# A change to a kernel

A Trainium2 kernel in Tile for eight cores. Each change is traced through the code before it is run; then its result is given, and at the end why.

## The inputs

From the reference program:

~~~python
D_MODEL = 1024
BATCH = 1
SEQ = 256
DEPTH = 1
HEAD_DIM = 64
MOBA_HEADS = 8
SB_HEADS = 8
MOBA_WIDTH = MOBA_HEADS * HEAD_DIM
SB_WIDTH = SB_HEADS * HEAD_DIM
MOBA_BLOCK = 256
MOBA_TOPK = 3
MOBA_Q_CHUNK = 16
SB_Q_BLOCK = 128
MEM_TOKENS = 256
X_HEADS = 4
X_HEAD_DIM = 128
X_WIDTH = X_HEADS * X_HEAD_DIM
D_FF = 4 * D_MODEL
IN_COLS = 3 * MOBA_WIDTH + 3 * SB_WIDTH + 2 * D_MODEL
RMS_EPS = 1e-6
NEG = -1e30
kernel_name = "hybrid_moba_stickbreak_gated_block"
_drawn_inputs = setup_float32
def setup_float32(seed: int = 0) -> dict:
    key = jax.random.key(0)
    ks = jax.random.split(key, 20)
    def w(k, shape, fan_in):
        return jax.random.normal(k, shape, jnp.float32) * (fan_in ** -0.5)
    def gain(k, shape):
        return 1.0 + 0.02 * jax.random.normal(k, shape, jnp.float32)
    L = DEPTH
    return {
        "x": jax.random.normal(ks[0], (BATCH, SEQ, D_MODEL), jnp.float32),
        "mem": jax.random.normal(ks[1], (BATCH, MEM_TOKENS, D_MODEL), jnp.float32),
        "g_mix": gain(ks[2], (L, D_MODEL)),
        "w_in": w(ks[3], (L, D_MODEL, IN_COLS), D_MODEL),
        "w_br_moba": w(ks[4], (L, MOBA_WIDTH, D_MODEL), MOBA_WIDTH),
        "w_br_sb": w(ks[5], (L, SB_WIDTH, D_MODEL), SB_WIDTH),
        "w_out": w(ks[6], (L, D_MODEL, D_MODEL), D_MODEL),
        "g_cross": gain(ks[7], (L, D_MODEL)),
        "g_mem": gain(ks[8], (L, D_MODEL)),
        "w_xq": w(ks[9], (L, D_MODEL, X_WIDTH), D_MODEL),
        "w_xkv": w(ks[10], (L, D_MODEL, 2 * X_WIDTH), D_MODEL),
        "w_xo": w(ks[11], (L, X_WIDTH, D_MODEL), X_WIDTH),
        "g_mlp": gain(ks[12], (L, D_MODEL)),
        "w_up": w(ks[13], (L, D_MODEL, D_FF), D_MODEL),
        "w_down": w(ks[14], (L, D_FF, D_MODEL), D_FF),
        "g_final": gain(ks[15], (D_MODEL,)),
    }
def setup_float32(seed=0):
    import zlib
    import numpy as np
    out = dict(_drawn_inputs(seed))
    spreads = {}
    factors = {'g_mix': 5.273, 'g_cross': 8.0, 'g_mem': 8.0, 'g_mlp': 9.989, 'g_final': 8.056}
    for name, (base, spread) in spreads.items():
        noise = np.random.default_rng([zlib.crc32(name.encode()), seed]).standard_normal(out[name].shape)
        drawn = base * np.exp(spread * noise) if base else spread * noise
        out[name] = __import__('jax').numpy.asarray(drawn.astype(out[name].dtype))
    for name, factor in factors.items():
        out[name] = (out[name] * factor).astype(out[name].dtype)
    return out
def setup_inputs():
    return {k: jnp.asarray(v).astype(jnp.bfloat16) for k, v in setup_float32(0).items()}
~~~

## The kernel

This version passes the check below.

~~~python
from concourse import mybir, bass
from concourse import masks
from concourse.libnrt import PhysicalAddress, get_dma_mask_from_physical, logical_to_physical_core_id
BF = mybir.dt.bfloat16
F16 = mybir.dt.float16
F32 = mybir.dt.float32
ACT = mybir.ActivationFunctionType
OP = mybir.AluOpType
AX = mybir.AxisListType
ALL8 = ("core_a", "core_b", "hbm")
GROUPS = [list(range(8))]
EPS = 1e-6
def input_shard_spec():
    return {
        "w_br_moba": (None, None, ALL8),
        "w_br_sb": (None, None, ALL8),
        "w_out": (None, ALL8, None),
        "w_xkv": (None, None, ALL8),
        "w_up": (None, None, ALL8),
        "w_down": (None, ALL8, None),
    }
def kernel(tc, ins, outs):
    nc = tc.nc
    out = outs[0]
    x_d, mem_d, w_in = ins["x"][0], ins["mem"][0], ins["w_in"][0]
    w_qkv = w_in[:, 0:3072].rearrange("(p k) (t j h c) -> p k t j h c", k=8, t=2, j=3, h=8)
    w_gate = w_in[:, 3072:5120].rearrange("(p k) (t s c) -> p k t s c", k=8, t=2, s=8)
    with tc.manual_schedule(), tc.sbuf_pool(name="sb", bufs=1) as sb, tc.psum_pool(name="ps", bufs=7) as psp, tc.psum_pool(name="pw", bufs=1) as pwp:
        def T(name, shape, dt):
            return sb.tile(shape, dt, name=name)
        def PS(name, shape, dt=F32):
            return psp.tile(shape, dt, name=name, tag="ps")
        e0 = T("e0", [128, 8, 256], F16)
        e1 = [T("e1a", [128, 8, 128], F16), T("e1b", [128, 8, 128], F16)]
        e2 = [T("e2a", [128, 8, 128], F16), T("e2b", [128, 8, 128], F16)]
        e4 = [T("e4a", [128, 8, 64], BF), T("e4b", [128, 8, 64], BF), T("e4c", [128, 8, 128], BF)]
        pieces = [(0, (0, 1, 2, 3)), (1, (0, 1, 2, 3)), (0, (4, 5, 6, 7)), (1, (4, 5, 6)), (1, (7,))]
        e5 = [T("e5" + "abcde"[n], [128, 8, 16 * len(cbs)], BF) for n, (h, cbs) in enumerate(pieces)]
        e6 = T("e6", [32, 8, 1024], BF)
        shared = [t[:] for t in [e0] + e1 + e2 + e4 + e5 + [e6]]
        with tc.collective(replica_groups=GROUPS, shared_outs=shared, sems=15) as cc:
            sem = cc.sems
            def gather(i, dst, src):
                n = cc.remote_dma_broadcast_einops(dst[:], src, remote_sem=sem[i], repeat="R p f -> S p R f")
                cc.wait_inc(sem[i], n, acquire=[dst[:]])
            def alltoall(i, dst, src):
                n = cc.remote_dma_broadcast_einops(dst[:], src, remote_sem=sem[i], rearrange="R p S f -> S p R f")
                cc.wait_inc(sem[i], n, acquire=[dst[:]])
            def after(dma, inst):
                tc.add_manual_dep(dma.ins, inst.ins.name, mybir.DependencyInfo(mybir.DependencyClass.Sync, mybir.DependencyReason.DATA))
            x_t = T("x_t", [128, 2, 1024], BF)
            xv = x_d.rearrange("(t p) d -> p t d", p=128)
            pid_s = nc.sync.partition_id()
            nc.scalar.dma_start(out=x_t[:, 0], in_=xv[:, 0])
            nc.scalar.dma_start(out=x_t[:, 1], in_=xv[:, 1])
            gmix = T("gmix", [128, 8], BF)
            nc.scalar.dma_start(out=gmix[:], in_=ins["g_mix"][0].rearrange("(p k) -> p k", k=8))
            nc.scalar.preload_act_table_set("natural_log_exp_and_others")
            wqk = [None, None]
            for t in (1, 0):
                wqk[t] = T("wqk%d" % t, [128, 8, 2, 64], BF)
                for j in range(2):
                    nc.sync.dma_start(out=wqk[t][:, :, j], in_=w_qkv[:, :, t, j, bass.ds(pid_s, 1), :].rearrange("p k a c -> p k (a c)"))
            wv = T("wv", [128, 8, 2, 64], BF)
            for t in (1, 0):
                nc.sync.dma_start(out=wv[:, :, t], in_=w_qkv[:, :, t, 2, bass.ds(pid_s, 1), :].rearrange("p k a c -> p k (a c)"))
            wg = T("wg", [128, 8, 2, 128], BF)
            for t in range(2):
                nc.sync.dma_start(out=wg[:, :, t], in_=w_gate[:, :, t, bass.ds(pid_s, 1), :].rearrange("p k a c -> p k (a c)"))
            mem_t = T("mem_t", [128, 2, 1024], BF)
            nc.sync.dma_start(out=mem_t[:, 0], in_=mem_d[0:128, :])
            nc.sync.dma_start(out=mem_t[:, 1], in_=mem_d[128:256, :])
            wbr = T("wbr", [128, 8, 128], BF)
            nc.sync.dma_start(out=wbr[0:64], in_=ins["w_br_moba"][0].rearrange("(s d) c -> d s c", d=64))
            nc.sync.dma_start(out=wbr[64:128], in_=ins["w_br_sb"][0].rearrange("(s d) c -> d s c", d=64))
            gmem = T("gmem", [128, 8], BF)
            nc.sync.dma_start(out=gmem[:], in_=ins["g_mem"][0].rearrange("(p k) -> p k", k=8))
            glr = T("glr", [24, 128], BF)
            nc.sync.dma_start(out=glr[0:8], in_=ins["g_cross"][0].rearrange("(k p) -> k p", p=128))
            nc.sync.dma_start(out=glr[8:16], in_=ins["g_mlp"][0].rearrange("(k p) -> k p", p=128))
            nc.sync.dma_start(out=glr[16:24], in_=ins["g_final"][0:1024].rearrange("(k p) -> k p", p=128))
            wo = T("wo", [128, 1024], BF)
            nc.sync.dma_start(out=wo[:, 0:256], in_=ins["w_out"][0][:, 0:256])
            nones = T("nones", [128, 128], BF)
            nc.vector.memset(nones[:], -1.0)
            wz = T("wz", [128, 512], BF)
            nc.vector.memset(wz[:], 0.0)
            idb = T("idb", [128, 128], BF)
            masks.make_identity(nc, idb[:])
            id2 = T("id2", [128, 2, 256], BF)
            nc.vector.memset(id2[:], 0.0)
            ones_m = T("ones_m", [128, 128], BF)
            nc.vector.memset(ones_m[:], 1.0 / 1024)
            ones_h = T("ones_h", [128, 128], F16)
            nc.vector.memset(ones_h[:], 1.0)
            epst = T("epst", [128, 1], F32)
            nc.vector.memset(epst[:], EPS)
            ngm = T("ngm", [128, 128], BF)
            nc.vector.memset(ngm[:], 0.0)
            slopes = T("slopes", [128, 8], F32)
            for h in range(8):
                nc.vector.memset(slopes[:, h:h + 1], 2.0 ** (-(h + 1)))
            nsuf = T("nsuf", [128, 128], BF)
            nc.gpsimd.affine_select(out=nsuf[:], in_=nones[:], pattern=[[-1, 128]], compare_op=OP.is_ge, fill=0.0, base=0, channel_multiplier=1)
            nc.gpsimd.affine_select(out=ngm[:], in_=ngm[:], pattern=[[1, 128]], compare_op=OP.is_gt, fill=-1e30, base=0, channel_multiplier=-1)
            ali = T("ali", [128, 384], F32)
            nc.gpsimd.iota(ali[:, 0:128], pattern=[[1, 128]], base=0, channel_multiplier=-1, allow_small_or_imprecise_dtypes=True)
            nc.gpsimd.iota(ali[:, 128:384], pattern=[[1, 256]], base=-128, channel_multiplier=-1, allow_small_or_imprecise_dtypes=True)
            nc.gpsimd.affine_select(out=ali[:, 0:128], in_=ali[:, 0:128], pattern=[[-1, 128]], compare_op=OP.is_ge, fill=-1e32, base=0, channel_multiplier=1)
            nc.gpsimd.affine_select(out=ali[:, 128:384], in_=ali[:, 128:384], pattern=[[-1, 256]], compare_op=OP.is_ge, fill=-1e32, base=128, channel_multiplier=1)
            pid_p = nc.gpsimd.partition_id()
            gmem_f = T("gmem_f", [128, 8], F32)
            slope = T("slope", [128, 1], F32)
            nc.gpsimd.tensor_copy(slope[:], slopes[:, bass.ds(pid_p, 1)])
            ali_b = T("ali_b", [128, 384], BF)
            nc.gpsimd.tensor_scalar(ali_b[:], ali[:], slope[:], None, op0=OP.mult)
            sel = T("sel", [128, 2, 32], BF)
            nc.gpsimd.tensor_copy(id2[:, 0, 0:128], idb[:])
            nc.gpsimd.tensor_copy(id2[:, 1, 128:256], idb[:])
            nc.gpsimd.tensor_copy(sel[:], id2[:].rearrange("p u (k e) -> p u k e", e=8)[:, :, :, bass.ds(pid_p, 1)].rearrange("p u k e -> p u (k e)"))
            nc.gpsimd.memset(e6[:].rearrange("p r j -> p (r j)").bitcast(F32), 0.0)
            warm = pwp.tile([128, 512], F32, name="warm", tag="pw")
            def keep_warm(n):
                for _ in range(n):
                    nc.tensor.matmul(warm[:], nones[:], wz[:], start=True, stop=True)
            keep_warm(5)
            idf = T("idf", [128, 128], F32)
            nc.vector.tensor_copy(idf[:], idb[:])
            dm16 = T("dm16", [128, 16], F32)
            nc.vector.tensor_reduce(dm16[:], idb[:].rearrange("p (c t) -> p t c", t=16), axis=AX.X, op=OP.add)
            idh = T("idh", [128, 128], F16)
            nc.vector.tensor_copy(idh[:], idb[:])
            gmix_f = T("gmix_f", [128, 8], F32)
            junk = T("junk", [128, 1024], F32)
            xss = T("xss", [128, 2], F32)
            rstd = T("rstd", [128, 2], F32)
            junk2 = T("junk2", [128, 1024], BF)
            nc.vector.scalar_tensor_tensor(junk2[:], x_t[:, 0], 1.0 / 1024, x_t[:, 0], OP.mult, OP.mult, accum_out=xss[:, 0:1])
            nc.vector.tensor_copy(gmix_f[:], gmix[:])
            nc.scalar.activation(junk[:], x_t[:, 1], ACT.Square, scale=1.0 / 32, accum_out=xss[:, 1:2])
            xg = T("xg", [128, 8, 256], F16)
            pts = [PS("pt", [128, 2, 256], BF) for _ in range(4)]
            for t in range(2):
                for k in range(8):
                    nc.tensor.transpose(pts[k // 2][:, k % 2, t * 128:t * 128 + 128], x_t[:, t, k::8], idb[:])
            def evac_x(k):
                if k >= 6:
                    nc.scalar.activation(xg[:, k], pts[k // 2][:, k % 2], ACT.Copy, scale=gmix_f[:, k:k + 1])
                else:
                    nc.vector.tensor_scalar(xg[:, k], pts[k // 2][:, k % 2], gmix_f[:, k:k + 1], None, op0=OP.mult)
            nc.scalar.activation(rstd[:], xss[:], ACT.Ln, bias=epst[:])
            nc.scalar.activation(rstd[:], rstd[:], ACT.Exp, scale=-0.5)
            for k in (0, 1, 2, 3, 6, 7):
                evac_x(k)
            for k in (4, 5):
                evac_x(k)
            keep_warm(1)
            zps = PS("zps", [128, 384])
            nc.tensor.matmul(zps[:, 0:128], idb[:], ngm[:], start=True, stop=True)
            nc.tensor.matmul(zps[:, 256:384], idb[:], ngm[:], start=False, stop=True, skip_group_check=True)
            rps = PS("rps", [128, 256])
            qkp = {}
            def qk_mm(t, ks, first):
                for k in ks:
                    nc.tensor.matmul(qkp[t][:], wqk[t][:, k].rearrange("p j c -> p (j c)"), xg[:, k], start=(first and k == ks[0]), stop=(k == 5))
            qkp[1] = PS("qkp", [128, 256])
            qk_mm(1, (0, 1, 2), True)
            for t in range(2):
                nc.tensor.matmul(rps[:, t * 128:t * 128 + 128], rstd[:, t:t + 1].to_broadcast([128, 128]), idf[:], start=True, stop=True)
            qk_mm(1, (3, 6, 7, 4, 5), False)
            rbc = T("rbc", [128, 256], F32)
            nc.scalar.copy(rbc[:], rps[:])
            qTs = [T("qTa", [128, 256], F32), T("qTb", [128, 256], F16)]
            kTs = [T("kTa", [128, 256], F32), T("kTb", [128, 256], F16)]
            for t in (1, 0):
                if t == 0:
                    qkp[t] = PS("qkp", [128, 256])
                    qk_mm(0, (0, 1, 2, 3, 6, 7, 4, 5), True)
                r0 = 64 * t
                nc.vector.scalar_tensor_tensor(qTs[t][r0:r0 + 64], qkp[t][0:64], 0.125, rbc[0:64], OP.mult, OP.mult)
                nc.vector.tensor_tensor(kTs[t][r0:r0 + 64], qkp[t][64:128], rbc[64:128], op=OP.mult)
            sps = [PS("sps", [128, 128]), PS("sps", [128, 256])]
            nc.tensor.matmul(sps[1][:], idb[:], ali_b[:, 128:384], start=True, stop=True)
            nc.tensor.matmul(sps[0][:], idb[:], ali_b[:, 0:128], start=True, stop=True)
            nc.tensor.matmul(zps[:, 0:256], kTs[1][64:128, 0:128], qTs[1][64:128, :], start=False, stop=True, skip_group_check=True)
            nc.tensor.matmul(zps[:, 256:384], kTs[1][64:128, 128:256], qTs[1][64:128, 128:256], start=False, stop=True, skip_group_check=True)
            vps = [PS("vps", [128, 128]) for _ in range(2)]
            def v_mm(t):
                for k in range(8):
                    nc.tensor.matmul(vps[t][:], xg[:, k, t * 128:t * 128 + 128], wv[:, k].rearrange("p t c -> p (t c)"), start=(k == 0), stop=(k == 7))
            v_mm(0)
            nc.tensor.matmul(sps[1][:], qTs[0][0:64, 128:256], kTs[0][0:64, :], start=False, stop=True, skip_group_check=True)
            nc.tensor.matmul(sps[0][:], qTs[0][0:64, 0:128], kTs[0][0:64, 0:128], start=False, stop=True, skip_group_check=True)
            az = T("az", [128, 384], F32)
            l_t = T("l_t", [128, 384], F16)
            r_hi = T("r_hi", [128, 384], BF)
            r_lo = T("r_lo", [128, 384], BF)
            nmx = T("nmx", [128, 2], F32)
            prc = T("prc", [128, 2], F32)
            psum_ = T("psum_", [128, 2], F32)
            p_t = T("p_t", [128, 384], F16)
            a_t = T("a_t", [128, 384], F16)
            v_t = T("v_t", [128, 2, 128], F16)
            tsl = (slice(0, 128), slice(128, 384))
            def suffix(lh, lo, rh):
                nc.tensor.matmul(zps[:, 0:384], lh[:], rh[:], start=False, stop=True, skip_group_check=True)
                nc.tensor.matmul(zps[:, 128:256], lo[:], rh[:, 256:384], start=False, stop=True, skip_group_check=True)
            def gate_mm(t, ks):
                for k in ks:
                    nc.tensor.matmul(gps[t][:], wg[:, k, t], xg[:, k], start=(k == 0), stop=(k == 7))
            r_f = T("r_f", [128, 384], F32)
            nc.scalar.activation(az[:], zps[:], ACT.Abs)
            nc.vector.tensor_scalar(r_f[:], zps[:], 0.0, None, op0=OP.max)
            nc.scalar.activation(az[:], az[:], ACT.Exp, scale=-1.0)
            nc.scalar.activation(l_t[:], az[:], ACT.Ln, bias=1.0)
            nc.vector.tensor_copy(r_hi[:], r_f[:])
            for t in (1, 0):
                nc.vector.tensor_reduce(nmx[:, t:t + 1], sps[t][:], axis=AX.X, op=OP.max, negate=True)
            nc.vector.tensor_tensor(r_lo[:], r_f[:], r_hi[:], op=OP.subtract)
            gps = [PS("gps", [128, 256]), PS("gps", [128, 256])]
            v_mm(1)
            suffix(nsuf, nones, r_hi)
            suffix(nsuf, nones, l_t)
            suffix(nsuf, nones, r_lo)
            nc.scalar.activation(v_t[:, 0], vps[0][:], ACT.Copy, scale=rstd[:, 0:1])
            for t in (1, 0):
                nc.scalar.activation(p_t[:, tsl[t]], sps[t][:], ACT.Exp, bias=nmx[:, t:t + 1], accum_out=psum_[:, t:t + 1])
                nc.vector.reciprocal(prc[:, t:t + 1], psum_[:, t:t + 1])
                nc.vector.tensor_scalar(p_t[:, tsl[t]], p_t[:, tsl[t]], prc[:, t:t + 1], None, op0=OP.mult)
            nc.scalar.activation(v_t[:, 1], vps[1][:], ACT.Copy, scale=rstd[:, 1:2])
            nc.scalar.activation(a_t[:], zps[:], ACT.Exp)
            mss = T("mss", [128, 3], F32)
            nc.scalar.activation(junk[:], mem_t[:, 0], ACT.Square, accum_out=mss[:, 0:1])
            nc.scalar.preload_act_table_set("sigmoid_and_others")
            ptp = [PS("ptp", [128, 128], F16), PS("ptp", [128, 256], F16)]
            pT = T("pT", [128, 384], F16)
            for i in range(2):
                nc.tensor.transpose(ptp[1][:, 128 * i:128 * i + 128], p_t[:, 128 + 128 * i:256 + 128 * i], idh[:])
            nc.vector.tensor_copy(pT[:, 128:384], ptp[1][:])
            gate_mm(0, range(0, 4))
            nc.tensor.transpose(ptp[0][:], p_t[:, 0:128], idh[:])
            nc.vector.tensor_copy(pT[:, 0:128], ptp[0][:])
            gate_mm(0, range(4, 6))
            gt = T("gt", [128, 2, 256], F32)
            def gate_act(t):
                nc.vector.tensor_tensor(gt[:, t], gps[t][:], rbc[:], op=OP.mult)
                nc.scalar.activation(gt[:, t], gt[:, t], ACT.Sigmoid)
            ops = [PS("ops", [128, 128]) for _ in range(2)]
            o_t = [T("o_ta", [128, 128], F16), T("o_tb", [128, 128], F16)]
            for h in range(2):
                for r0, src in ((64, a_t), (0, pT)):
                    nc.tensor.matmul(ops[h][r0:r0 + 64, :], v_t[:, 0, r0:r0 + 64], src[:, 128 * h:128 * h + 128], start=True, stop=(h == 0), tile_position=(0, r0))
                    if h == 1:
                        nc.tensor.matmul(ops[h][r0:r0 + 64, :], v_t[:, 1, r0:r0 + 64], src[:, 256:384], start=False, stop=True, tile_position=(0, r0))
                i_o = nc.vector.tensor_copy(o_t[h][:], ops[h][:])
                gather(1 + h, e1[h], o_t[h][:])
            nc.gpsimd.tensor_copy(gmem_f[:], gmem[:])
            after(nc.sync.dma_start(out=wo[:, 256:1024], in_=ins["w_out"][0][:, 256:1024]), i_o)
            wxkv = T("wxkv", [128, 8, 128], BF)
            nc.sync.dma_start(out=wxkv[:], in_=ins["w_xkv"][0].rearrange("(p k) c -> p k c", k=8))
            wxq = T("wxq", [128, 8, 512], BF)
            wxq_d = ins["w_xq"][0].rearrange("(k p) c -> p k c", p=128)
            for ks in (slice(0, 2), slice(2, 4), slice(4, 6)):
                nc.sync.dma_start(out=wxq[:, ks], in_=wxq_d[:, ks])
            mrs = T("mrs", [128, 2], F32)
            mg = T("mg", [128, 8, 256], F16)
            mps = [None] * 4
            gate_mm(0, range(6, 8))
            def mem_sq(h):
                hs = slice(512 * h, 512 * h + 512)
                nc.vector.scalar_tensor_tensor(junk2[:, hs], mem_t[:, 1, hs], 1.0, mem_t[:, 1, hs], OP.mult, OP.mult, accum_out=mss[:, 1 + h:2 + h])
            gate_act(0)
            mem_sq(0)
            gate_mm(1, range(8))
            def mem_tr(i):
                if i == 0:
                    mps[i] = pwp.tile([128, 2, 256], BF, name="mps_w", tag="pw")
                else:
                    mps[i] = PS("mps", [128, 2, 256], BF)
                for k in range(2):
                    for u in range(2):
                        nc.tensor.transpose(mps[i][:, k, u * 128:u * 128 + 128], mem_t[:, u, 2 * i + k::8], idb[:])
            mem_tr(0)
            glp = PS("glp", [128, 24], BF)
            nc.tensor.transpose(glp[:], glr[:], idb[0:24, 0:24])
            gl = T("gl", [128, 24], BF)
            def evac_mem(k, eng):
                if eng is nc.vector:
                    nc.vector.tensor_scalar(mg[:, k], mps[k // 2][:, k % 2], gmem_f[:, k:k + 1], None, op0=OP.mult)
                else:
                    nc.scalar.activation(mg[:, k], mps[k // 2][:, k % 2], ACT.Copy, scale=gmem_f[:, k:k + 1])
            gate_act(1)
            nc.scalar.preload_act_table_set("natural_log_exp_and_others")
            nc.vector.tensor_copy(gl[:], glp[:])
            mem_sq(1)
            nc.vector.tensor_tensor(mss[:, 1:2], mss[:, 1:2], mss[:, 2:3], op=OP.add)
            nc.scalar.activation(mrs[:], mss[:, 0:2], ACT.Ln, scale=1.0 / 1024, bias=epst[:])
            nc.scalar.activation(mrs[:], mrs[:], ACT.Exp, scale=-0.5)
            mrs_h = T("mrs_h", [128, 2], F16)
            mrs_l = T("mrs_l", [128, 2], F16)
            m0 = T("m0", [128, 256], F16)
            m1 = T("m1", [128, 256], F16)
            m_t = T("m_t", [128, 256], F16)
            for h in range(2):
                yps = [PS("yps", [128, 128]) for t in range(2)]
                for s in range(8):
                    for t in range(2):
                        nc.tensor.matmul(yps[t][:], wbr[64 * t:64 * t + 64, s], e1[h][64 * t:64 * t + 64, s], start=(s == 0), stop=(s == 7), tile_position=(64 * t, 0))
                ts = slice(128 * h, 128 * h + 128)
                nc.vector.tensor_tensor(m0[:, ts], yps[0][:], gt[:, 0, ts], op=OP.mult)
                nc.vector.tensor_tensor(m1[:, ts], yps[1][:], gt[:, 1, ts], op=OP.mult)
                nc.vector.tensor_tensor(m_t[:, ts], m0[:, ts], m1[:, ts], op=OP.add)
            mem_tr(1)
            nc.vector.tensor_copy(mrs_h[:], mrs[:])
            nc.vector.tensor_tensor(mrs_l[:], mrs[:], mrs_h[:], op=OP.subtract)
            evac_mem(0, nc.vector)
            xp = [T("xpa", [128, 8, 4, 32], F16), T("xpb", [128, 8, 4, 32], F16)]
            wps = {}
            for h in range(2):
                for j in range(2):
                    wps[h, j] = PS("wp_", [128, 4, 128])
                    for c in range(4):
                        cb = 4 * j + c
                        nc.tensor.matmul(wps[h, j][:, c], wo[:, 128 * cb:128 * cb + 128], m_t[:, 128 * h:128 * h + 128], start=True, stop=True)
            def evac_w(copy, h, j):
                return copy(xp[j][:, :, :, 16 * h:16 * h + 16].rearrange("p s c t -> p c s t"), wps[h, j][:].rearrange("p c (t s) -> p c s t", s=8))
            for h in range(2):
                evac_w(nc.scalar.copy, h, 0)
                i_xp = evac_w(nc.vector.tensor_copy, h, 1)
            for j in range(2):
                alltoall(3 + j, e2[j], xp[j][:].rearrange("p s c t -> p s (c t)"))
            mem_tr(2)
            mem_tr(3)
            for k in (3, 2, 4, 5):
                evac_mem(k, nc.scalar)
            for k in (1, 6, 7):
                evac_mem(k, nc.vector)
            kvps = PS("kvps", [128, 256])
            def kv_mm(ks):
                for k in ks:
                    nc.tensor.matmul(kvps[:], wxkv[:, k], mg[:, k], start=(k == 0), stop=(k == 5))
            mrp = PS("mrp", [128, 256])
            for u in range(2):
                for v, m in enumerate((mrs_h, mrs_l)):
                    nc.tensor.matmul(mrp[:, u * 128:u * 128 + 128], m[:, u:u + 1].to_broadcast([128, 128]), idh[:], start=(v == 0), stop=(v == 1))
            mrbc = T("mrbc", [128, 256], F32)
            nc.scalar.copy(mrbc[:], mrp[:])
            after(nc.sync.dma_start(out=wxq[:, 6:8], in_=wxq_d[:, 6:8]), i_xp)
            xt = [PS("xta", [128, 4, 32]), PS("xtb", [128, 4, 32])]
            x1g = T("x1g", [128, 8, 32], F16)
            sq = T("sq", [128, 8, 32], BF)
            for h in range(2):
                for c in range(4):
                    cb = 4 * h + c
                    for u in range(2):
                        nc.tensor.matmul(xt[h][:, c], x_t[:, u, 128 * cb:128 * cb + 128], sel[:, u], start=(c == 0 and u == 0), stop=True, skip_group_check=True)
            kv_mm((0, 3, 1, 2, 4, 6, 7, 5))
            kv_t = T("kv_t", [128, 256], F16)
            def x1_half(h):
                for r in range(8):
                    nc.tensor.matmul(xt[h][:].rearrange("p c t -> p (c t)"), idh[:], e2[h][:, r], start=False, stop=True, skip_group_check=True)
                hs = slice(4 * h, 4 * h + 4)
                if h == 1:
                    nc.scalar.activation(sq[:, hs], xt[h][:], ACT.Square)
                nc.vector.tensor_tensor(x1g[:, hs], xt[h][:], gl[:, hs].unsqueeze(2).to_broadcast([128, 4, 32]), op=OP.mult)
                if h == 0:
                    nc.scalar.activation(sq[:, hs], xt[h][:], ACT.Square)
            i_kv = nc.vector.tensor_tensor(kv_t[:], kvps[:], mrbc[:], op=OP.mult)
            gather(0, e0, kv_t[:])
            x1_half(0)
            x1_half(1)
            wxo = T("wxo", [128, 4, 1024], BF)
            wxo_d = ins["w_xo"][0].rearrange("(k p) c -> p k c", p=128)
            for i in range(4):
                d = nc.sync.dma_start(out=wxo[:, :, 256 * i:256 * i + 256], in_=wxo_d[:, :, 256 * i:256 * i + 256])
                if i == 0:
                    after(d, i_kv)
            wup = T("wup", [128, 8, 512], BF)
            wup_d = ins["w_up"][0].rearrange("(k p) c -> p k c", p=128)
            for ks in (slice(0, 2), slice(4, 5)):
                nc.sync.dma_start(out=wup[:, ks], in_=wup_d[:, ks])
            q2p = PS("q2p", [128, 4, 32])
            def q2_mm(ks):
                for k in ks:
                    for h in range(4):
                        nc.tensor.matmul(q2p[:, h], wxq[:, k, 128 * h:128 * h + 128], x1g[:, k], start=(k == 0 and h == 0), stop=(k == 7), skip_group_check=True)
            ssp = PS("ssp", [128, 32])
            def ss_mm(ks):
                for k in ks:
                    nc.tensor.matmul(ssp[:], ones_m[:], sq[:, k], start=(k == 0), stop=(k == 7))
            q2_mm(range(0, 4))
            ss_mm(range(8))
            q2_mm(range(4, 8))
            r1 = T("r1", [128, 32], F32)
            q2T = T("q2T", [128, 4, 32], F16)
            nc.scalar.activation(r1[:], ssp[:], ACT.Ln, bias=epst[:])
            nc.scalar.activation(r1[:], r1[:], ACT.Exp, scale=-0.5)
            nc.vector.scalar_tensor_tensor(q2T[:], q2p[:], 128 ** -0.5, r1[:].unsqueeze(1).to_broadcast([128, 4, 32]), OP.mult, OP.mult)
            s2p = PS("s2p", [128, 256])
            for h in range(4):
                nc.tensor.matmul(s2p[32 * h:32 * h + 32, :], q2T[:, h], e0[:, h], start=True, stop=True, tile_position=(0, 32 * h))
            vx = T("vx", [128, 4, 2, 128], F16)
            vtp = [PS("vtp", [128, 2, 2, 128], F16) for _ in range(2)]
            for h in range(4):
                for m in range(2):
                    nc.tensor.transpose(vtp[h // 2][:, h % 2, m], e0[:, 4 + h, 128 * m:128 * m + 128], idh[:])
            nm2 = T("nm2", [128, 1], F32)
            nc.vector.tensor_reduce(nm2[:], s2p[:], axis=AX.X, op=OP.max, negate=True)
            nc.vector.tensor_copy(vx[:, 0:2], vtp[0][:])
            p2 = T("p2", [128, 256], F16)
            l2 = T("l2", [128, 1], F32)
            nc.scalar.activation(p2[:], s2p[:], ACT.Exp, bias=nm2[:], accum_out=l2[:])
            nc.scalar.copy(vx[:, 2:4], vtp[1][:])
            nc.vector.reciprocal(l2[:], l2[:])
            p2tp = PS("p2tp", [128, 2, 128], F16)
            for m in range(2):
                nc.tensor.transpose(p2tp[:, m], p2[:, 128 * m:128 * m + 128], idh[:])
            dl = T("dl", [128, 128], F16)
            nc.vector.tensor_scalar(dl[:], idh[:], l2[:], None, op0=OP.mult)
            lbp = PS("lbp", [128, 128])
            nc.tensor.matmul(lbp[:], ones_h[:], dl[:], start=True, stop=True)
            p2T = T("p2T", [128, 2, 128], F16)
            nc.vector.tensor_copy(p2T[:], p2tp[:])
            o2p = PS("o2p", [128, 4, 32])
            for h in range(4):
                for m in range(2):
                    nc.tensor.matmul(o2p[:, h], vx[:, h, m], p2T[:, m, 32 * h:32 * h + 32], start=(m == 0), stop=(m == 1))
            lb = T("lb", [128, 4, 32], F32)
            nc.scalar.copy(lb[:], lbp[:].rearrange("p (h t) -> p h t", h=4))
            o2T = T("o2T", [128, 4, 32], F16)
            nc.vector.tensor_tensor(o2T[:], o2p[:], lb[:], op=OP.mult)
            warm = pwp.tile([128, 512], F32, name="warm2", tag="pw")
            keep_warm(2)
            hblocks = [(0, 1), (4, 5), (2, 3, 6, 7)]
            h3 = [T("h3" + "abc"[n], [128, len(cbs), 32], BF) for n, cbs in enumerate(hblocks)]
            sq2 = T("sq2", [128, 8, 2, 2, 16], BF)
            i_h3 = []
            def x2_blocks(n, o, c0):
                j = c0 // 4
                for cb in (c0, c0 + 1):
                    for h in range(4):
                        nc.tensor.matmul(xt[j][:, cb % 4], wxo[:, h, 128 * cb:128 * cb + 128], o2T[:, h], start=False, stop=True, skip_group_check=True)
                i_h3.append(nc.vector.tensor_tensor(h3[n][:, o:o + 2], xt[j][:, c0 % 4:c0 % 4 + 2], gl[:, 8 + c0:10 + c0].unsqueeze(2).to_broadcast([128, 2, 32]), op=OP.mult))
            for n, cbs in enumerate(hblocks):
                for o in range(0, len(cbs), 2):
                    x2_blocks(n, o, cbs[o])
                gather((5, 6, 12)[n], e4[n], h3[n][:].rearrange("p c t -> p (c t)"))
            for j in range(2):
                nc.scalar.activation(sq2[:, 4 * j:4 * j + 4].rearrange("p c h i t -> p (c h) i t"), xt[j][:].rearrange("p c (h t) -> p (c h) t", h=2).unsqueeze(2).to_broadcast([128, 8, 2, 16]), ACT.Square)
            for k in (5, 2, 3, 6, 7):
                d = nc.sync.dma_start(out=wup[:, k], in_=wup_d[:, k])
                if k in (5, 6):
                    after(d, i_h3[0 if k == 5 else 3])
            wdn = T("wdn", [128, 4, 1024], BF)
            wdn_d = ins["w_down"][0].rearrange("(k p) c -> p k c", p=128)
            for i in range(4):
                fs, cs = slice(2 * (i % 2), 2 * (i % 2) + 2), slice(512 * (i // 2), 512 * (i // 2) + 512)
                nc.sync.dma_start(out=wdn[:, fs, cs], in_=wdn_d[:, fs, cs])
            keep_warm(1)
            ups = [PS("ups", [128, 256]) for _ in range(4)]
            u2 = T("u2", [128, 4, 256], BF)
            u_r = T("u_r", [128, 4, 256], BF)
            def up_mm(n):
                cbs = hblocks[n]
                e4v = e4[n][:].rearrange("p r (c t) -> p c r t", c=len(cbs))
                order = [(i, f) for i in range(min(2, len(cbs))) for f in range(4)] + [(i, f) for f in range(4) for i in range(2, len(cbs))]
                for i, f in order:
                        k = cbs[i]
                        nc.tensor.matmul(ups[f][:], wup[:, k, 128 * f:128 * f + 128], e4v[:, i], start=(k == 0), stop=(k == 7))
            up_mm(0)
            ss2p = PS("ss2p", [128, 32])
            for k in range(8):
                nc.tensor.matmul(ss2p[:].rearrange("p (h t) -> p h t", h=2), ones_m[:], sq2[:, k, :, 0], start=(k == 0), stop=(k == 7))
            d2 = T("d2", [128, 32], F32)
            nc.vector.tensor_scalar(d2[:], ss2p[:], EPS, None, op0=OP.add)
            x2d = T("x2d", [128, 8, 32], F32)
            x2d_h = T("x2d_h", [128, 8, 32], BF)
            x2d_l = T("x2d_l", [128, 8, 32], BF)
            for j in range(2):
                nc.vector.tensor_tensor(x2d[:, 4 * j:4 * j + 4], xt[j][:], d2[:].unsqueeze(1).to_broadcast([128, 4, 32]), op=OP.mult)
            ez = T("ez", [128, 32], F32)
            nc.vector.scalar_tensor_tensor(ez[:], d2[:], EPS, d2[:], OP.mult, OP.mult)
            nc.gpsimd.tensor_copy(x2d_h[:], x2d[:])
            nc.gpsimd.tensor_tensor(x2d_l[:], x2d[:], x2d_h[:], op=OP.subtract)
            def rows_ms(dst, sq_, cbs):
                for cb in cbs:
                    for g in range(4):
                        nc.tensor.matmul(dst[32 * g:32 * g + 32], sq_(cb).rearrange("p i t -> p (i t)"), ones_m[:, 0:1], start=(cb == 0), stop=(cb == 7), tile_position=(0, 32 * g), skip_group_check=True)
            up_mm(1)
            up_mm(2)
            for f in range(4):
                nc.scalar.activation(u_r[:, f], ups[f][:], ACT.Relu)
                nc.vector.tensor_tensor(u2[:, f], u_r[:, f], u_r[:, f], op=OP.mult)
            eb = T("eb", [128, 2], F32)
            ezd = T("ezd", [128, 2, 16], F32)
            for h in range(2):
                nc.vector.scalar_tensor_tensor(ezd[:, h], ez[:, 16 * h:16 * h + 16], 1.0, dm16[:], OP.mult, OP.mult, accum_out=eb[:, h:h + 1])
            u2v = u2[:].rearrange("p f (s h t) -> p f h s t", s=8, h=2)
            p5 = [T("p5" + "abcde"[n], [128, 8, len(cbs), 16], BF) for n, (h, cbs) in enumerate(pieces)]
            for n, (h, cbs) in enumerate(pieces):
                tiles = [cbs[i:i + 2] for i in range(0, len(cbs), 2)]
                dps = [PS("dps", [128, len(bs), 128]) for bs in tiles]
                for fs in (((0,), (1,), (2,), (3,)) if n == 0 else ((0, 1), (2, 3)) if n < 3 else ((0, 1, 2, 3),)):
                    for dp, bs in zip(dps, tiles):
                        for i, cb in enumerate(bs):
                            for f in fs:
                                nc.tensor.matmul(dp[:, i].rearrange("p (s t) -> p s t", s=8), wdn[:, f, 128 * cb:128 * cb + 128], u2v[:, f, h], start=(f == 0 and i == 0), stop=(f == 3), skip_group_check=True)
                for m, (dp, bs) in enumerate(zip(dps, tiles)):
                    dst = p5[n][:, :, 2 * m:2 * m + len(bs)].rearrange("p s b t -> p b s t")
                    (nc.vector.tensor_copy if m else nc.scalar.copy)(dst, dp[:].rearrange("p b (s t) -> p b s t", s=8))
                alltoall((7, 8, 9, 13, 14)[n], e5[n], p5[n][:].rearrange("p s b t -> p s (b t)"))
            zp = [[PS("zp", [128, 4, 16]) for q in range(2)] for h in range(2)]
            def preload(h):
                for q in range(2):
                    for v, part in enumerate((x2d_h, x2d_l)):
                        nc.tensor.matmul(zp[h][q][:], idb[:], part[:, 4 * q:4 * q + 4, 16 * h:16 * h + 16], start=(v == 0), stop=True, skip_group_check=True)
            sq3 = [T("sq3" + "ab"[h], [128, 8, 2, 16], BF) for h in range(2)]
            zg = [T("zg" + "ab"[h], [128, 8, 16], BF) for h in range(2)]
            fin = [T("fin" + "ab"[h], [128, 128], BF) for h in range(2)]
            r3 = [T("r3" + "ab"[h], [128, 1], F32) for h in range(2)]
            r3p, zr = {}, {}
            def zsum(n):
                h, cbs = pieces[n]
                q, o = cbs[0] // 4, cbs[0] % 4
                for r in range(8):
                    nc.tensor.matmul(zp[h][q][:, o:o + len(cbs)].rearrange("p c t -> p (c t)"), idb[:], e5[n][:, r], start=False, stop=True, skip_group_check=True)
            def square_gain(h, q):
                square(h, q)
                gain(h, q)
            def square(h, q):
                qs = slice(4 * q, 4 * q + 4)
                zv = zp[h][q][:].unsqueeze(2).to_broadcast([128, 4, 2, 16])
                nc.scalar.activation(sq3[h][:, qs], zv, ACT.Square)
            def gain(h, q):
                qs = slice(4 * q, 4 * q + 4)
                nc.vector.tensor_tensor(zg[h][:, qs], zp[h][q][:], gl[:, 16 + 4 * q:20 + 4 * q].unsqueeze(2).to_broadcast([128, 4, 16]), op=OP.mult)
            def sums(h, q):
                if q == 0:
                    r3p[h] = PS("r3p", [128, 1])
                rows_ms(r3p[h], lambda cb: sq3[h][:, cb], range(4 * q, 4 * q + 4))
            def to_rows(h):
                zr[h] = PS("zr", [128, 128])
                for g in range(4):
                    nc.tensor.matmul(zr[h][32 * g:32 * g + 32], zg[h][:, 2 * g:2 * g + 2].rearrange("p j t -> p (j t)"), idb[:], start=True, stop=True, tile_position=(0, 32 * g), skip_group_check=True)
            def norm(h):
                nc.scalar.activation(r3[h][:], r3p[h][:], ACT.Ln, bias=eb[:, h:h + 1])
                nc.scalar.activation(r3[h][:], r3[h][:], ACT.Exp, scale=-0.5)
            def finish(h):
                if h:
                    nc.vector.tensor_scalar(fin[h][:], zr[h][:], r3[h][:], None, op0=OP.mult)
                else:
                    nc.scalar.activation(fin[h][:], zr[h][:], ACT.Copy, scale=r3[h][:])
            preload(0)
            zsum(0)
            square_gain(0, 0)
            preload(1)
            zsum(1)
            square_gain(1, 0)
            zsum(2)
            square_gain(0, 1)
            sums(0, 0)
            zsum(3)
            sums(0, 1)
            norm(0)
            zsum(4)
            to_rows(0)
            finish(0)
            square(1, 1)
            gain(1, 1)
            sums(1, 0)
            sums(1, 1)
            norm(1)
            to_rows(1)
            finish(1)
            for arm in tc.SwitchCoreId([mybir.EngineType.Pool]):
                rank = arm.logical % 8
                masks_ = []
                for r in range(8):
                    src = logical_to_physical_core_id(arm.logical - rank + r, arm.node_id_4)
                    dst = logical_to_physical_core_id(arm.logical - rank, arm.node_id_4)
                    masks_.append(get_dma_mask_from_physical(src, dst))
                to = PhysicalAddress.from_phys(dst, node_id=arm.node_id_4)
                n_in = sum(bin(m).count("1") for m in masks_)
                for h in range(2):
                    for g in range(8):
                        cc.remote_dma(e6[16 * h:16 * h + 16, rank, 128 * g:128 * g + 128], fin[h][16 * g:16 * g + 16], remote_sem=sem[10 + h], pid=to.pnc, routing_id=to.rid, dma_engine_mask=masks_[rank])
                if rank == 0:
                    for h in range(2):
                        cc.wait_inc(sem[10 + h], 8 * n_in, acquire=[e6[16 * h:16 * h + 16]])
            ov = out[0].rearrange("(h t r) j -> h t r j", h=2, r=8)
            for h in range(2):
                nc.sync.dma_start(out=ov[h], in_=e6[16 * h:16 * h + 16])
~~~

## The check

Each version is built for the chip and then run in the instruction-level simulator with its race detector on. The run must end, and the outputs must be finite and agree with the reference within bounds. A version can fail by a data race, a semaphore race, a deadlock, NaN or inf, wrong values, a read of memory that it has not written, or a refusal by the build. The simulator fills memory that was never written with NaN and refuses most reads of bytes that still belong to an earlier tile. Tile gives a tile its slot at its first write; tiles of one tag take their slots in the order in which the code first writes them, while other ready work may be reordered; a deadlock over slots is found when the kernel is built.

## Change 1, to the kernel above

~~~diff
--- before.py
+++ after.py
@@ -36,8 +36,8 @@
         e4 = [T("e4a", [128, 8, 64], BF), T("e4b", [128, 8, 64], BF), T("e4c", [128, 8, 128], BF)]
         pieces = [(0, (0, 1, 2, 3)), (1, (0, 1, 2, 3)), (0, (4, 5, 6, 7)), (1, (4, 5, 6)), (1, (7,))]
         e5 = [T("e5" + "abcde"[n], [128, 8, 16 * len(cbs)], BF) for n, (h, cbs) in enumerate(pieces)]
-        e6 = T("e6", [32, 8, 1024], BF)
-        shared = [t[:] for t in [e0] + e1 + e2 + e4 + e5 + [e6]]
+        e6 = [nc.dram_tensor("e6" + "ab"[h], [16, 8, 1024], BF).ap() for h in range(2)]
+        shared = [t[:] for t in [e0] + e1 + e2 + e4 + e5] + e6
         with tc.collective(replica_groups=GROUPS, shared_outs=shared, sems=15) as cc:
             sem = cc.sems
             def gather(i, dst, src):
@@ -118,7 +118,6 @@
             nc.gpsimd.tensor_copy(id2[:, 0, 0:128], idb[:])
             nc.gpsimd.tensor_copy(id2[:, 1, 128:256], idb[:])
             nc.gpsimd.tensor_copy(sel[:], id2[:].rearrange("p u (k e) -> p u k e", e=8)[:, :, :, bass.ds(pid_p, 1)].rearrange("p u k e -> p u (k e)"))
-            nc.gpsimd.memset(e6[:].rearrange("p r j -> p (r j)").bitcast(F32), 0.0)
             warm = pwp.tile([128, 512], F32, name="warm", tag="pw")
             def keep_warm(n):
                 for _ in range(n):
@@ -565,14 +564,14 @@
             zsum(4)
             to_rows(0)
             finish(0)
+            gain(1, 1)
             square(1, 1)
-            gain(1, 1)
             sums(1, 0)
             sums(1, 1)
             norm(1)
             to_rows(1)
             finish(1)
-            for arm in tc.SwitchCoreId([mybir.EngineType.Pool]):
+            for arm in tc.SwitchCoreId([mybir.EngineType.Pool, mybir.EngineType.SP]):
                 rank = arm.logical % 8
                 masks_ = []
                 for r in range(8):
@@ -582,11 +581,11 @@
                 to = PhysicalAddress.from_phys(dst, node_id=arm.node_id_4)
                 n_in = sum(bin(m).count("1") for m in masks_)
                 for h in range(2):
-                    for g in range(8):
-                        cc.remote_dma(e6[16 * h:16 * h + 16, rank, 128 * g:128 * g + 128], fin[h][16 * g:16 * g + 16], remote_sem=sem[10 + h], pid=to.pnc, routing_id=to.rid, dma_engine_mask=masks_[rank])
+                    if True:
+                        cc.remote_dma(e6[h][:, rank].rearrange("t (g n) -> g t n", g=8), fin[h][:], remote_sem=sem[10 + h], pid=to.pnc, routing_id=to.rid, dma_engine_mask=masks_[rank])
                 if rank == 0:
                     for h in range(2):
-                        cc.wait_inc(sem[10 + h], 8 * n_in, acquire=[e6[16 * h:16 * h + 16]])
-            ov = out[0].rearrange("(h t r) j -> h t r j", h=2, r=8)
-            for h in range(2):
-                nc.sync.dma_start(out=ov[h], in_=e6[16 * h:16 * h + 16])
+                        cc.wait_inc(sem[10 + h], n_in, acquire=[e6[h]])
+                    ov = out[0].rearrange("(h t r) j -> h t r j", h=2, r=8)
+                    for h in range(2):
+                        nc.sync.dma_start(out=ov[h], in_=e6[h])
~~~

### Trace

1. The diff, hunk by hunk.
   - `e6` changes from one SBUF tile [32, 8, 1024] to two DRAM tensors [16, 8, 1024] BF, "e6a" and "e6b". `shared` takes their APs directly.
   - The GpSimd `memset` of `e6` goes.
   - `gain(1, 1)` (VectorE) and `square(1, 1)` (ScalarE) trade places. Both read `zp[1][1]`, writing `zg[1][:, 4:8]` and `sq3[1][:, 4:8]`.
   - `SwitchCoreId` takes SP as well as Pool.
   - Eight remote DMAs per half become one, from `fin[h][:]` [128, 128] into a rearranged view of `e6[h]`. Semaphores are `sem[10]` and `sem[11]`.
   - The wait target falls from `8 * n_in` to `n_in`.
   - The two output DMAs move under `if rank == 0` and read DRAM.

2. Name and indexing of `e6`. `"e6" + "ab"[h]` gives e6a and e6b, and no printed tile has either name. Each list entry is already an AP, so `e6[h][:, rank]` is [16, 1024] and `+ e6` joins APs to APs. The remaining uses are `acquire=[e6[h]]` and `in_=e6[h]`. No line still uses `e6[:]` or `e6[16 * h:...]`, so the naming closes.

3. Is the memset still needed? It supplied zeros for cores whose `e6` receives no remote write, since every core formerly executed `nc.sync.dma_start(out=ov[h], in_=e6[...])`. Now only rank 0 reads `e6`, so no other core reads an unwritten byte. On rank 0 each of the 8 ranks writes `[:, rank]`, 16 x 1024 elements per half. Together they fill [16, 8, 1024]. The suspicion of a NaN read closes on `if rank == 0:` and the slice `[:, rank]`. No wait was attached to the memset by hand, so its removal strands nothing. It also leaves no local write to be ordered against a remote one.

4. Are the other ranks' `out` buffers required? Before the change they received zeros from the memset, which cannot equal the reference output. A passing check therefore did not compare those values as the answer. Whether a never-written `out` on ranks 1 to 7 is inspected for finiteness lies outside the printed lines; this remains a small risk.

5. Element map of the remote DMA. `e6[h][:, rank].rearrange("t (g n) -> g t n", g=8)` has shape [8, 16, 128]: element (g, t, n) is row t, column 128g+n. The source is `fin[h][:]`, partition p, column n. Rows of `fin` come from `to_rows`: for group g', output partitions 32g' to 32g'+31 take `zg[h][:, 2 * g':2 * g' + 2]` flattened as (j t), so partition = 32g' + 16j + t = 16cb + t.
   - First: p=0 is cb 0, t 0, and lands at g=0, t=0.
   - Middle: p=69 is cb 4, t 5, and lands at g=4, t=5, columns 512 to 639.
   - Last: p=127 is cb 7, t 15, and lands at g=7, t=15, columns 896 to 1023.
   
   The old code sent `fin[h][16 * g:16 * g + 16]` to columns `128 * g`, which is the same map. Both sides hold 16384 elements.

6. Are the operands legal? The source steps partitions through dim 0 only. The Trainium skill says that an SBUF-side DMA pattern stepping partitions in a later dimension mis-addresses, and that blocking belongs in separate DMAs or on the DRAM side; the rearrange stands on the DRAM side. DRAM runs are 128 BF elements, 256 contiguous bytes, so no single-element descriptors arise. The shapes are [8, 16, 128] against [128, 128], however: equal in count and row-major order, unequal in rank. Whether `remote_dma` demands equal shapes is not settled by the printed lines. The kernel elsewhere often merges dimensions to match, as in `"p k a c -> p k (a c)"`. This is the chief open risk of a refusal. A second is whether `shared_outs` takes a plain DRAM AP.

7. Semaphore arithmetic. `n_in` sums the bits of the eight `masks_`. Formerly each rank sent 8 DMAs per half, and the target was `8 * n_in`. Hence one DMA adds popcount(mask) at the receiver. Now one DMA per rank per half adds `n_in` in all, matching `cc.wait_inc(sem[10 + h], n_in, ...)`. If every mask had 2 bits, the old total would be 128 and the new one 16. Half 0 uses sem[10] and half 1 sem[11]; gathers and all-to-alls use 0 to 9 and 12 to 14, so nothing else increments them. The target equals the full total, so no partial set can meet it. This closes both the hang and the early release.

8. Does the output DMA wait for arrival? `cc.wait_inc(... acquire=[e6[h]])` precedes `nc.sync.dma_start(out=ov[h], in_=e6[h])` in the same arm, and the acquired AP is the one read. The read is on SP, and SP is now in the switch list, so its instruction has an arm to live in. The Trainium skill says the full increment of a DMA means its data has landed. The wait covers all senders, so the remote writes precede the read provided the acquire is tracked for DRAM as it was for SBUF. The view `ov` is [2, 16, 8, 1024], and `ov[h]` is [16, 8, 1024], equal to `e6[h]`. Rows t*8 + r match row t, slot `rank`.

9. `fin` before the send. `finish(0)` writes all 128 partitions of `fin[0]` on ScalarE and `finish(1)` all of `fin[1]` on VectorE; both precede the switch. One DMA reading the whole tile depends on that one write, as the eight did. No later line overwrites `fin`.

10. The swapped pair. Both read bank `zp[1][1]` after `zsum(3)` and `zsum(4)`. VectorE and ScalarE reading one bank together would be a collision by the Trainium skill, but the tracker orders same-bank accesses by two engines; the order is now gain, then square. On ScalarE, `square(1, 1)` still follows `finish(0)`. On VectorE, gain needs only zsum(4). `sums(1, 1)` still follows square, and `to_rows(1)` still follows gain. No cycle arises.

11. PSUM slots. First writes keep their order: four `zp`, `r3p[0]`, `zr[0]`, `r3p[1]`, `zr[1]`. That is eight tiles on seven slots; by the last, `zp[0][0]` has finished with `square_gain(0, 0)`, so a slot can return. The swap adds no tile.

12. Core-to-core hazards. The kernel issues no DMA transpose (its transposes are on TensorE), so the remote-write hazard with crossbar transposes does not apply. SBUF use only falls.

13. Weighing. Counts, element map and ordering all close. The riskiest new access is SP's read of `e6[h]` after remote writes, closed by `cc.wait_inc(sem[10 + h], n_in, acquire=[e6[h]])`. Residual risk is a builder refusal over unequal AP ranks or a DRAM shared output, then unwritten outputs on other ranks. No printed line fails, so the forecast is a pass.

Verdict before the run: it passes the check (chance of passing: 69 in 100).

### Result

The version passed the check.

## Why change 1 passed

A near version produced NaN or inf:

~~~text
concourse.bass_interp.WorkerFailure: Worker process crashed during simulation: 2 (exit code 1), 4 (exit code 1), 5 (exit code 1), 6 (exit code 1), 7 (exit code 1), 8 (exit code 1)
Worker 2 raised bass_rust.NonfiniteError: e6a has 131072 nan elements, 100%
(The other workers' errors are in this exception's `raised`, and on stderr.)
~~~

From that version to this one:

~~~diff
--- before.py
+++ after.py
@@ -572,5 +572,5 @@
             to_rows(1)
             finish(1)
-            for arm in tc.SwitchCoreId([mybir.EngineType.Pool]):
+            for arm in tc.SwitchCoreId([mybir.EngineType.Pool, mybir.EngineType.SP]):
                 rank = arm.logical % 8
                 masks_ = []
@@ -587,5 +587,5 @@
                     for h in range(2):
                         cc.wait_inc(sem[10 + h], n_in, acquire=[e6[h]])
-            ov = out[0].rearrange("(h t r) j -> h t r j", h=2, r=8)
-            for h in range(2):
-                nc.sync.dma_start(out=ov[h], in_=e6[h])
+                    ov = out[0].rearrange("(h t r) j -> h t r j", h=2, r=8)
+                    for h in range(2):
+                        nc.sync.dma_start(out=ov[h], in_=e6[h])
~~~

The easiest place to break was the removal of `nc.gpsimd.memset(e6[:]...)`. Every `remote_dma` names `to`, computed from `arm.logical - rank`, so only the rank 0 core ever receives bytes in `e6`. Any other core that read `e6` would read memory that was never written.

In the near version `nc.sync.dma_start(out=ov[h], in_=e6[h])` stood after the switch, so every core ran it. Worker 2 stopped with "e6a has 131072 nan elements, 100%": 16 x 8 x 1024 = 131072, the whole of the first half's tensor. Six workers are listed as crashed: 2, 4, 5, 6, 7 and 8. That fits cores that received nothing in `e6`, although how workers number the ranks is not printed.

In this version the two DMAs stand under `if rank == 0:`, with SP among the switch engines. The same branch declares `cc.wait_inc(sem[10 + h], n_in, acquire=[e6[h]])`. That call stalls no engine itself; it makes the later read of `e6[h]` on that core wait for the arm's count. All eight ranks write `e6[h][:, rank]`, so the buffer is full at that count. The rule that never-written memory is NaN comes from the check's text; the failure comes from the message.

On a chip. No chip run of this version is shown, and a pass in the simulator leaves that open.

The trace in hindsight. The forecast was right. Step 3 decided it: "Now only rank 0 reads `e6`, so no other core reads an unwritten byte."

The count in step 11 holds: four `zp`, two `r3p` and two `zr` make eight tiles on seven slots, and in code order `zp[0][0]` is last read in `square_gain(0, 0)`, before `zr[1]` is first written.

The pass settles the doubts in steps 4 and 6: unequal ranks, DRAM shared outputs and unwritten `out` elsewhere were accepted. Steps 4 and 6 rested on what the printed lines do not settle.

To carry over. When a buffer's zero fill is removed and only one core receives remote writes into it, check that every read of the buffer is confined to that core and follows the acquire there.
